# Transformer block: top-k indexed attention, S5 branch, gates and feed-forward layer

A Trainium2 kernel in Tile, and a series of changes to it. Each change is traced through the code, then its result is given.

The kernel projects a normalised input through weight tiles. Each fp32 operand is split into a high and a low `F32R` part, and `gemm` sums three matmul products per contraction block in a `pg` tile of PSUM (a `px` tile where `pool` is passed). The list `main` holds the projection jobs, and between them the generators `s5`, `idx` and `tkg` are advanced step by step: the S5 scan, the index scores summed into `sc`, and the top-k threshold search. Results that do not stay in SBUF go through DRAM tiles such as `qiscr`, `uscr`, `gscr` and `mascr`. Attention then runs as `scores` and `weighted` per query block and head group, interleaved with the gated branches, and `job_out` adds the residual before the feed-forward part. Semaphores and slots come from the tracked reads and writes of each tile, in the order in which the code issues them.

## The kernel

This version passes the check below. Parts that the changes do not touch are left out, as marked.

~~~python
import math
from contextlib import ExitStack
import concourse.bass as bass
import concourse.tile as tile
from concourse import mybir
from concourse._compat import with_exitstack
F32 = mybir.dt.float32
F32R = mybir.dt.float32r
I32 = mybir.dt.int32
BF16 = mybir.dt.bfloat16
AF = mybir.ActivationFunctionType
OP = mybir.AluOpType
AX = mybir.AxisListType
PSUM = bass.MemoryType.PSUM
P = 128
D = 1024
L = 1024
KT = 8
EPS = 1e-6
NEG = -1e30
TOPK = 256
NA = 4
QSCALE = 1.0 / math.sqrt(128.0)
TINY = 2.0 ** -126
LIM = -4.9999996974480125e+29
FFN = 2816
FT = FFN // P
T_KI, T_V, T_U, T_Q, T_QI, T_GA, T_GB, T_GLU, T_BRA, T_BRB, T_OUT, T_FFN = (
# ... lines 29 to 32 left out
SSV = 5
GPW = 4
YJ = 28
S5R = (2, 3, 3)
RAWT = None
LATE = (3, 2, 1, 0)
FP = (6, 7)
IDXR = (2, 3, 2, 2)
TK0 = 21
BRA1 = (2,)
BRB0 = 9
PGB = 4
BRB1 = 4
@with_exitstack
def block_kernel(ctx, tc, xT, gv, wk, wfo, rope, s5s, s5b, s5c, ldt, dsk, cst, cm, out):
    nc = tc.nc
    V, S, G, PE, SP = nc.vector, nc.scalar, nc.gpsimd, nc.tensor, nc.sync
    const = ctx.enter_context(tc.tile_pool(name="const", bufs=1))
    dram = ctx.enter_context(tc.tile_pool(name="dram", bufs=1, space=bass.MemoryType.DRAM))
    wp = ctx.enter_context(tc.tile_pool(name="wp", bufs=2))
    pg = ctx.enter_context(tc.tile_pool(name="pg", bufs=PGB, space=PSUM))
    px = ctx.enter_context(tc.tile_pool(name="px", bufs=8 - PGB, space=PSUM))
    gvt = const.tile([P, 3, KT], F32, name="gvt")
    S.dma_start(out=gvt, in_=gv)
    ones = const.tile([P, 1], F32, name="ones")
    V.memset(ones, 1.0)
    warm = const.tile([P, 1], F32, name="warm")
    S.activation(warm, ones, AF.Copy)
    ident = const.tile([P, P], F32, name="ident")
    S.dma_start(out=ident, in_=cst[0])
    def dm(eng, out, in_):
        eng.dma_start(out=out.bitcast(F32), in_=in_.bitcast(F32))
    def r32(ap):
        return ap.bitcast(F32)
    n_w, wx = [0], []
    def load_w(t, kt=KT, src=None, eng=None):
        raw = wp.tile([P, KT, P], F32, tag="raw", name="raw")
        SP.dma_start(out=raw[:, :kt], in_=wk[t] if src is None else src)
        pool = wx[0] if wx and n_w[0] % 3 == 2 else wp
        n_w[0] += 1
        hi = pool.tile([P, KT, P], F32R, tag="whi", name="whi")
        lo = pool.tile([P, KT, P], F32R, tag="wlo", name="wlo")
        (eng or S.copy)(hi[:, :kt], raw[:, :kt])
        V.tensor_tensor(lo[:, :kt], raw[:, :kt], r32(hi[:, :kt]), op=OP.subtract)
        return hi, lo
    POOLW = G.tensor_copy
    def rstd_bcast(pool, ss, dst, cols, keep=None, pool2=None):
        n = (cols.stop - cols.start) // P
        pp, tag = pool2 or (px, "x")
        sm = pp.tile([P, 512], F32, tag=tag, name="ssm")
# ... lines 83 to 85 left out
        v = pool.tile([P, 8], F32, tag="rs_v", name="rs_v")
        r = pool.tile([P, 8], F32, tag="rs_r", name="rs_r")
        t = pool.tile([P, 8], F32, tag="rs_t", name="rs_t")
# ... lines 89 to 99 left out
        for j0 in range(0, n, 4):
            w = min(4, n - j0)
            bc = pp.tile([P, 512], F32, tag=tag, name="bc")
            for j in range(w):
# ... lines 104 to 107 left out
    ALL = slice(0, L)
    HALVES = [H0, H1]
    off = [0]
    for i in range(2, 8):
        off.append(off[-1] + P * (i + 1))
    mp = tc.alloc_tile_pool(name="mp", bufs=1)
    sc = mp.tile([P, off[-1]], F32, name="sc")
    seg = lambda i: sc[:, off[i - 2]:off[i - 1]]
    rqi = mp.tile([P, KT], F32, name="rqi")
    rq = mp.tile([P, KT], F32, name="rq")
    nrq = mp.tile([P, KT], F32, name="nrq")
    cmz = mp.tile([P, 256], F32, name="cmz")
    V.memset(cmz[:, :P], 0.0)
    S.dma_start(out=cmz[:, P:], in_=cm)
    hp = tc.alloc_tile_pool(name="hp", bufs=1)
    h_hi = hp.tile([P, KT, L], F32R, name="h_hi")
    h_lo = hp.tile([P, KT, L], F32R, name="h_lo")
    rb = hp.tile([P, L], F32, name="rb")
    def head(first_w):
        with tc.tile_pool(name="xp", bufs=1, side="right") as xp:
            ss = [xp.tile([P, L], F32, name=f"ss{j}") for j in range(2)]
            ws = []
            for k in range(KT):
                x = (xp.tile([P, L], F32, tag="x", name="x", bufs=4) if k < 4 else
                     ep.tile([P, L], F32, tag=("eh", "el")[k % 2], name="x"))
                SP.dma_start(out=x, in_=xT[k * P:(k + 1) * P])
                if k < len(first_w):
                    ws.append(load_w(first_w[k]))
                g = gvt[:, 0, k:k + 1]
                S.activation(h_hi[:, k], x, AF.Copy, scale=g)
                V.scalar_tensor_tensor(h_lo[:, k], x, g, r32(h_hi[:, k]), op0=OP.mult, op1=OP.subtract)
                if k == 0:
# ... lines 140 to 149 left out
    kscr = dram.tile([2, 2, P, L], F32R, name="kscr")
    vscr = dram.tile([2, KT, P, 256], F32R, name="vscr")
    qscr = dram.tile([KT, P, 8, 2, P], F32R, name="qscr")
    qiscr = dram.tile([2, 64, 16, 768], F32R, name="qiscr")
    gscr = dram.tile([2, KT, P, L], F32, name="gscr")
    mascr = dram.tile([KT, P, L], F32, name="mascr")
    oscr = dram.tile([2, P, 8, 512], F32R, name="oscr")
    mscr = dram.tile([KT, P, 512], F32, name="mscr")
    x2scr = dram.tile([KT, P, L], F32, name="x2scr")
    hscr = dram.tile([FT, P, L], F32, name="hscr")
    uscr = [dram.tile([8, P, P], F32, name=f"uscr{b}") for b in range(8)]
    yscr = [dram.tile([P, 8, P], F32, name=f"yscr{b}") for b in range(8)]
    ep = tc.alloc_tile_pool(name="ep", bufs=2, side="right")
    tk = tc.alloc_tile_pool(name="tk", bufs=1, side="right")
    ip = tc.alloc_tile_pool(name="ip", bufs=1, side="right")
    ki1 = ip.tile([P, L], F32R, name="ki1")
    ki2 = ip.tile([P, L], F32R, name="ki2")
    wq = ip.tile([P, 6, 16], F32, name="wq")
    def split(hi, lo, src):
        S.copy(hi, src)
        V.tensor_tensor(lo, src, r32(hi), op=OP.subtract)
    def split_rb(hi, lo, ps, c):
        t = ep.tile([P, 512], F32, tag="et", name="et")[:, :c.stop - c.start]
        V.tensor_tensor(t, ps, rb[:, c], op=OP.mult)
        S.copy(hi, t)
        V.tensor_tensor(lo, t, r32(hi), op=OP.subtract)
        return t
    def gemm(ws, act, evac, chunks=HALVES, pool=None):
        hi, lo = ws
        for c in chunks:
            n = c.stop - c.start
            full = px.tile([P, 512], F32, tag="x", name="gx") if pool else pg.tile([P, 512], F32, tag="g", name="g")
            ps = full[:, :n]
            for k in range(KT):
                PE.matmul(ps, hi[:, k], act[0][:, k, c], start=(k == 0), stop=False)
                PE.matmul(ps, hi[:, k], act[1][:, k, c], start=False, stop=False)
                PE.matmul(ps, lo[:, k], act[0][:, k, c], start=False, stop=(k == KT - 1))
            evac(c, ps)
    H = (h_hi, h_lo)
    def hilo(width=L):
        hi = ep.tile([P, L], F32R, tag="eh", name="eh")
        lo = ep.tile([P, L], F32R, tag="el", name="el")
        return hi[:, :width], lo[:, :width]
    def table(tag, k, c):
        t = rp.tile([P, 512], F32, tag=tag, name=tag)[:, :c.stop - c.start]
        S.dma_start(out=t, in_=rope[k, :, c])
        return t
    def job_ki(ws):
        ra = rp.tile([P, L], F32, tag="t3", name="ra")
        def evac(c, ps):
            c0, s0 = table("t0", 0, c), table("t1", 1, c)
            G.tensor_tensor(c0, c0, rb[:, c], op=OP.mult)
            G.tensor_tensor(s0, s0, rb[:, c], op=OP.mult)
            xs = rp.tile([P, 512], F32, tag="t4", name="xs")
            V.tensor_tensor(ra[:, c], ps, c0, op=OP.mult)
            for q in range(4):
                o = q ^ 1
                S.copy(xs[32 * q:32 * q + 32], ps[32 * o:32 * o + 32])
            V.tensor_tensor(xs, xs, s0, op=OP.mult)
            V.tensor_tensor(ra[:, c], ra[:, c], xs, op=OP.add)
# ... lines 210 to 218 left out
    def job_kn(j, ws, pool=None):
        hi, lo = hilo()
        pw = px.tile([P, 512], F32, tag="x", name="pw") if j == 0 else None
        def evac(c, ps):
            t = split_rb(hi[:, c], lo[:, c], ps, c)
            if j == 0:
                for i in range(max(2, c.start // P), c.stop // P):
                    PE.transpose(pw[:, (i - 2) * 16:(i - 1) * 16], t[:16, i * P - c.start:(i + 1) * P - c.start],
                                 ident[:16, :16])
# ... lines 228 to 234 left out
        if j == 0:
            S.activation(wq.rearrange("p i h -> p (i h)"), pw[:, :96], AF.Copy, scale=0.25)
    def rope2(x1, x2, c, s):
        n = x1.shape[1]
        t1 = rp.tile([P, 512], F32, tag="t4", name="t1")[:, :n]
        t2 = rp.tile([P, 512], F32, tag="t5", name="t2")[:, :n]
        V.tensor_tensor(t1, x2, s, op=OP.mult)
        G.tensor_tensor(t2, x1, s, op=OP.mult)
        V.tensor_tensor(x1, x1, c, op=OP.mult)
        V.tensor_tensor(x1, x1, t1, op=OP.subtract)
        G.tensor_tensor(x2, x2, c, op=OP.mult)
        V.tensor_tensor(x2, x2, t2, op=OP.add)
    QC = [slice(256, 640), slice(640, 1024)]
    def heads_job(base, b1, b2, tab, chunks, w, t0, put):
        def jobs(b):
            xt = rp.tile([P, L], F32, tag=("t2" if b == b1 else "t3"), name="xt")[:, :w]
            gemm(load_w(base + b), H, lambda c, ps: S.copy(xt[:, c.start - t0:c.stop - t0], ps), chunks)
            state[b] = xt
            if b == b2:
                for c in chunks:
                    o = slice(c.start - t0, c.stop - t0)
                    rope2(state[b1][:, o], state[b2][:, o], table("t0", tab, c), table("t1", tab + 1, c))
                for bb in (b1, b2):
                    hi, lo = hilo(w)
                    split(hi, lo, state[bb])
                    put(bb, hi, lo)
        def plain(b):
            hi, lo = hilo(w)
            gemm(load_w(base + b), H,
                 lambda c, ps: split(hi[:, c.start - t0:c.stop - t0], lo[:, c.start - t0:c.stop - t0], ps), chunks)
            put(b, hi, lo)
        state = {}
        order = [b1, b2] + [b for b in range(8) if b not in (b1, b2)]
        return [(lambda b=b: jobs(b)) if b in (b1, b2) else (lambda b=b: plain(b)) for b in order]
    def put_qi(b, hi, lo):
        for part, t in ((0, hi), (1, lo)):
            dm(SP, qiscr[part, 8 * b:8 * b + 8].rearrange("d h t -> (d h) t"), t)
    def put_q(b, hi, lo):
        for part, t in ((0, hi), (1, lo)):
            dm(SP, qscr[:, 16 * b:16 * b + 16, :, part, :].rearrange("i d h t -> (d h) i t"),
               t.rearrange("p (i t) -> p i t", i=8))
    def job_u(b):
        o = ep.tile([P, L], F32, tag="eh", name="uo")
        ov = o.rearrange("p (s c) -> p s c", s=8)
        gemm(load_w(T_U + b), H,
             lambda c, ps: V.tensor_tensor(ov[:, :, c.start // 8:c.stop // 8], ps.rearrange("p (c s) -> p s c", s=8),
                                           rb[:, c].rearrange("p (c s) -> p s c", s=8), op=OP.mult))
        SP.dma_start(out=uscr[b].rearrange("s r c -> r s c"), in_=o.rearrange("p (s c) -> p s c", s=8))
    def job_gate(w, m):
        o = ep.tile([P, L], F32, tag="eh", name="go")
        gemm(load_w((T_GA, T_GB)[w] + m, eng=POOLW if 8 * w + m >= GPW else None), H, lambda c, ps: S.copy(o[:, c], ps))
        G.tensor_tensor(o, o, rb, op=OP.mult)
        SP.dma_start(out=gscr[w, m], in_=o)
    def job_v(d):
        o = ep.tile([P, L], F32, tag="eh", name="vo")
        gemm(load_w(T_V + d), H, lambda c, ps: V.tensor_tensor(o[:, c], ps, rb[:, c], op=OP.mult))
        hi, lo = hilo()
        for c in range(2):
            pv = px.tile([P, 512], F32, tag="x", name="pv")
            for j in range(4):
                PE.transpose(pv[:, j * P:(j + 1) * P], o[:, (4 * c + j) * P:(4 * c + j + 1) * P], ident)
            split(hi[:, c * 512:(c + 1) * 512], lo[:, c * 512:(c + 1) * 512], pv)
        for part, t in ((0, hi), (1, lo)):
            dm(SP, vscr[part, :, :, d * P:(d + 1) * P].rearrange("k p d -> p k d"),
               t.rearrange("p (k d) -> p k d", k=8))
    def pieces(i):
        nk = P * (i + 1)
        n = -(-nk // 512)
        w = nk // n
        return [slice(j * w, (j + 1) * w) for j in range(n)]
    def job_idx(h):
        st = ip.tile([P, 768], F32R, tag="st", name="st", bufs=2)
        dm(SP, st, qiscr[:, :, h].rearrange("a d t -> (a d) t"))
        for i in range(2, 8):
            for c in pieces(i):
                n = c.stop - c.start
                ps = px.tile([P, 512], F32, tag="x", name="ips")[:, :n]
                q = st[:, (i - 2) * P:(i - 1) * P]
                PE.matmul(ps, q, ki1[:, c], start=True, stop=False)
                PE.matmul(ps, q, ki2[:, c], start=False, stop=True)
                S.activation(ps, ps, AF.Relu, scale=rqi[:, i:i + 1])
                V.scalar_tensor_tensor(seg(i)[:, c], ps, wq[:, i - 2, h:h + 1], seg(i)[:, c],
                                       op0=OP.mult, op1=OP.add)
# ... lines 318 to 320 left out
    scp = tc.alloc_tile_pool(name="scp", bufs=1, side="right")
    GR = 64
    wr = scp.tile([P, GR, 9], F32, name="wr")
    wi = scp.tile([P, GR, 9], F32, name="wi")
    wfr = scp.tile([P, GR, 8], F32, name="wfr")
    wfs = scp.tile([P, GR, 8], F32, name="wfs")
    r8 = scp.tile([P, GR], F32, name="r8")
    qh = scp.tile([P, GR // 2], F32, name="qh")
    ql = scp.tile([P, GR // 2], F32, name="ql")
    cvec = scp.tile([P, P], F32, name="cvec")
    hpi = scp.tile([P, 1], F32, name="hpi")
    dk = scp.tile([16, GR], F32, name="dk")
    toep = [scp.tile([P, 4, P], F32, name=f"toep{j}") for j in range(2)]
    MAGIC = 12582912.0
    TWO_PI_S = 6.2831850
    def s5_consts():
        tp = sct
        n_t = [0]
        def T():
            n_t[0] += 1
            return tp.tile([P, GR], F32, name=f"c{n_t[0]}")
        ts = lambda o, a, s1, s2, o0, o1=None: V.tensor_scalar(o, a, s1, s2, op0=o0, **({"op1": o1} if o1 else {}))
        tt = lambda o, a, b, op: V.tensor_tensor(o, a, b, op=op)
        stt = lambda o, a, sc_, b, o0, o1: V.scalar_tensor_tensor(o, a, sc_, b, op0=o0, op1=o1)
        MU, AD, SU = OP.mult, OP.add, OP.subtract
        ai2 = tp.tile([P, 2, GR], F32, name="ai2")
# ... lines 347 to 355 left out
        def rnd(o, a, mul=1.0):
            ts(o, a, mul, MAGIC, MU, AD)
            ts(o, o, MAGIC, None, SU)
        def expm1_parts(x):
            n, r, q, e = T(), T(), T(), T()
            ei = tp.tile([P, GR], I32, name=f"ei{n_t[0]}")
            rnd(n, x, 1.4426950408889634)
            ts(n, n, -126.0, 127.0, OP.max, OP.min)
            stt(r, n, -0.693145751953125, x, MU, AD)
            stt(r, n, -1.42860682030941723e-6, r, MU, AD)
# ... lines 366 to 370 left out
            return q, ei.bitcast(F32)
        dt, x, th = T(), T(), T()
        q, p2 = expm1_parts(ld)
        stt(dt, q, 1.0, p2, AD, MU)
        tt(x, ar, dt, MU)
        tt(th, ai, dt, MU)
        q, p2 = expm1_parts(x)
        mag, em1 = T(), T()
# ... lines 379 to 381 left out
        n, r = T(), T()
        rnd(n, th, 1.0 / (2 * math.pi))
        stt(r, n, -6.28125, th, MU, AD)
        stt(r, n, -C2A, r, MU, AD)
# ... lines 386 to 413 left out
        u1 = tp.tile([P, GR, 4], F32, name="u1")
        u2 = tp.tile([P, GR, 4], F32, name="u2")
# ... lines 416 to 438 left out
        rh = tp.tile([P, GR], F32R, name="rh")
# ... lines 440 to 455 left out
    def s5_angles(b, sp):
        MU, AD, SU = OP.mult, OP.add, OP.subtract
        gt = G.tensor_tensor
        W = [P, 4, P]
        t1, t2 = [sp.tile(W, F32, tag=t, name=t) for t in ("t1", "t2")]
        t3 = sp.tile([P, 4, 9, 16], F32, tag="m2", name="t3").rearrange("p g s c -> p (g s c)")[:, :512]
# ... lines 462 to 468 left out
        gt(t1, t1, t2, op=AD)
        V.tensor_scalar(t1, t1, 0.5, -0.5, op0=OP.min, op1=OP.max)
        S.activation(t2, t1, AF.Abs)
        return t1, t2
    def s5_half(b, hf, sp, U, ang):
        g0 = b * 8 + hf * 4
        gs = slice(g0, g0 + 4)
        MU, AD, SU = OP.mult, OP.add, OP.subtract
        gt = G.tensor_tensor
        W = [P, 4, P]
        def T(tag, bufs=1):
            return sp.tile(W, F32, tag=tag, name=tag, bufs=bufs)
        bco = lambda t, e0, n: t[:, gs, e0:e0 + n, None].to_broadcast([P, 4, n, 16])
        bb = sp.tile([P, 2, 4, 16], F32, tag="bb", name="bb")
        cc = sp.tile([P, 2, 4, 16], F32, tag="cc", name="cc")
        SP.dma_start(out=bb, in_=s5b[:, :, gs])
        SP.dma_start(out=cc, in_=s5c[:, :, gs])
        V.tensor_scalar(cc[64:, 0], cc[64:, 0], -1.0, None, op0=MU)
        bx = lambda t, j, n: t[:, j, :, None, :].to_broadcast([P, 4, n, 16])
        m2 = sp.tile([P, 4, 9, 16], F32, tag="m2", name="m2")
        bt = sp.tile([P, 4, 8, 16], F32, tag="bt", name="bt")
# ... lines 490 to 492 left out
        ct1 = sp.tile([P, 4, 9, 16], F32, tag="ct1", name="ct1", bufs=2)
# ... lines 494 to 497 left out
        pt = px.tile(W, F32, tag="x", name="s5t")
# ... lines 499 to 501 left out
        pk = px.tile(W, F32, tag="x", name="s5k")
        for g in range(4):
            PE.matmul(pk[:16, g], bt[:, g, 7], ct1[:, g, 0:8], start=True, stop=True)
        kt = sp.tile([16, 4, P], F32, tag="kt", name="kt")
        dd = sp.tile([16, 4, 16], F32, tag="dd", name="dd")
# ... lines 507 to 516 left out
        for o, sg in ((0, 1.0), (64, -1.0)):
            S.activation(sn[o:o + 64], at_, AF.Sin, scale=sg * TWO_PI_S)
            S.activation(cs[o:o + 64], ab, AF.Sin, scale=-TWO_PI_S, bias=hpi[64 * hf:64 * hf + 64])
        yield
        pa = px.tile(W, F32, tag="x", name="s5a")
# ... lines 522 to 536 left out
        py = px.tile(W, F32, tag="x", name="s5y")
# ... lines 538 to 540 left out
        ys = sp.tile(W, F32, tag="ys", name="ys")
# ... lines 542 to 544 left out
    def s5_batch(b, sp):
        U = sp.tile([P, 8, P], F32, tag="U", name="U", bufs=1)
        SP.dma_start(out=U, in_=uscr[b].rearrange("s (ci g) c -> (s ci) g c", g=8))
        ang = s5_angles(b, sp)
        yield
        for hf in range(2):
            yield from s5_half(b, hf, sp, U, ang)
    def topk():
        bits = tk.tile([P, 6], I32, name="bits")
        cand = tk.tile([P, 6], I32, name="cand")
        cnt = tk.tile([P, 6], F32, name="cnt")
        thr = tk.tile([P, 6], F32, name="thr")
        msk = tk.tile([P, 6], I32, name="msk")
        lim = tk.tile([P, 6], F32, name="lim")
        junk = tk.tile([P, L], BF16, name="junk")
        junk2 = tk.tile([P, L], BF16, name="junk2")
        zero = tk.tile([P, 1], F32, name="zero")
# ... lines 562 to 564 left out
        def count_v(t, j, op=OP.is_ge):
            n = P * (j + 3)
            V.tensor_scalar(junk[:, :n], seg(j + 2), t[:, j:j + 1], None, op0=op, op1=OP.add,
                            accum_out=cnt[:, j:j + 1])
# ... lines 569 to 573 left out
        for k in range(30, -1, -1):
            V.tensor_scalar(cand, bits, 1 << k, None, op0=OP.bitwise_xor)
            for j in range(6):
                n = P * (j + 3)
                if j < NA:
                    S.activation(junk2[:, :n], seg(j + 2), AF.Sign, bias=cand.bitcast(F32)[:, j:j + 1], scale=-1.0,
                                 accum_out=cnt[:, j:j + 1])
                else:
# ... lines 582 to 601 left out
        for i in range(7, 1, -1):
            n = P * (i + 1)
            x, t = seg(i), thr[:, i - 2:i - 1]
            eq = ep.tile([P, L], F32, tag="eh", name="eq")
            pre = ep.tile([P, L], F32, tag="el", name="pre")
# ... lines 607 to 615 left out
    def job_glu(m, ya):
        def evac(c, ps):
            sg = ep.tile([P, 512], F32, tag="et", name="sg")
            t = ep.tile([P, 512], F32, tag="et", name="yt")
            S.activation(sg, ps, AF.Sigmoid)
            V.tensor_tensor(t, r32(y_hi[:, m, c]), r32(y_lo[:, m, c]), op=OP.add)
            V.tensor_tensor(t, t, sg, op=OP.mult)
            split(ya[0][:, m, c], ya[1][:, m, c], t)
        gemm(load_w(T_GLU + m, eng=POOLW), (y_hi, y_lo), evac)
    def gate_in(w, m, c):
        t = ep.tile([P, L], F32, tag="eh", name="gate")[:, :c.stop - c.start]
        SP.dma_start(out=t, in_=gscr[w, m, :, c])
        S.activation(t, t, AF.Sigmoid)
        return t
    def ksteps(ws, act, c, ps):
        hi, lo = ws
        for k in range(KT):
            PE.matmul(ps, hi[:, k], act[0][:, k, c], start=(k == 0), stop=False)
            PE.matmul(ps, hi[:, k], act[1][:, k, c], start=False, stop=False)
            PE.matmul(ps, lo[:, k], act[0][:, k, c], start=False, stop=(k == KT - 1))
            yield
    def branch_a(ya):
        nxt = load_w(T_BRA, eng=POOLW)
        for m in range(8):
            ws, gt_ = nxt, gate_in(0, m, ALL)
            for c in HALVES:
                ps = pg.tile([P, 512], F32, tag="g", name="g")
                yield from ksteps(ws, ya, c, ps)
                V.tensor_tensor(gt_[:, c], ps, gt_[:, c], op=OP.mult)
                if m < 7 and c is H0:
                    nxt = load_w(T_BRA + m + 1, eng=POOLW)
            SP.dma_start(out=mascr[m], in_=gt_)
    def branch_b(ob, c, put):
        nxt = load_w(T_BRB)
        for m in range(8):
            ws, gt_ = nxt, gate_in(1, m, c)
            ma = ep.tile([P, L], F32, tag="el", name="ma")[:, :512]
            SP.dma_start(out=ma, in_=mascr[m, :, c])
            if m < 7:
                nxt = load_w(T_BRB + m + 1)
            ps = pg.tile([P, 512], F32, tag="g", name="g")
            yield from ksteps(ws, ob, c, ps)
            V.tensor_tensor(gt_, ps, gt_, op=OP.mult)
            V.tensor_tensor(gt_, gt_, ma, op=OP.add)
            put(m, gt_)
    def scores(i, g, kk, at, pr):
        nk = P * (i + 1)
        q = at.tile([P, 4, 2, P], F32R, tag="q", name="q", bufs=2)
        dm(SP, q, qscr[i, :, 4 * g:4 * g + 4])
        mask = cmz[:, P * (1 - i):] if i < 2 else seg(i)
        mx = at.tile([P, 4, 4], F32, tag="mx", name="mx", bufs=2)
        for h in range(4):
            p = at.tile([P, L], F32, tag="p", name="p", bufs=8)
            pc = pieces(i)
            for n, c in enumerate(pc):
                ps = px.tile([P, 512], F32, tag="x", name="sps")[:, :c.stop - c.start]
                PE.matmul(ps, q[:, h, 0], kk[g][0][:, c], start=True, stop=False)
                PE.matmul(ps, q[:, h, 0], kk[g][1][:, c], start=False, stop=False)
                PE.matmul(ps, q[:, h, 1], kk[g][0][:, c], start=False, stop=True)
                V.tensor_tensor_reduce(p[:, c], ps, mask[:, c], scale=1.0,
                                       scalar=(-3e38 if n == 0 else mx[:, h, n - 1:n]),
                                       op0=OP.add, op1=OP.max, accum_out=mx[:, h, n:n + 1])
            n = len(pc)
            V.tensor_scalar(mx[:, h, 2:3], mx[:, h, n - 1:n], nrq[:, i:i + 1], None, op0=OP.mult)
            S.activation(p[:, :nk], p[:, :nk], AF.Exp, bias=mx[:, h, 2:3], scale=rq[:, i:i + 1],
                         accum_out=mx[:, h, 3:4])
            V.reciprocal(mx[:, h, 3:4], mx[:, h, 3:4])
            if h % 2 or i < 4:
                V.tensor_scalar(p[:, :nk], p[:, :nk], mx[:, h, 3:4], None, op0=OP.mult)
            else:
                S.activation(p[:, :nk], p[:, :nk], AF.Copy, scale=mx[:, h, 3:4])
            pr.append(p)
            yield
    def weighted(i, g, vv, at, pr, ob):
        def flip(kb):
            pt = pg.tile([P, 512], F32, tag="g", name="pt")
            for h in range(4):
                PE.transpose(pt[:, h * P:(h + 1) * P], pr[h][:, kb * P:(kb + 1) * P], ident)
            th = at.tile([P, 512], F32R, tag="th", name="th", bufs=2)
            tl = at.tile([P, 512], F32R, tag="tl", name="tl", bufs=2)
            split(th, tl, pt)
            return th, tl
        t = flip(0)
        po = pg.tile([P, 512], F32, tag="g", name="po")
        for kb in range(i + 1):
            nt = flip(kb + 1) if kb < i else None
            th, tl = t
            PE.matmul(po, vv[g][0][:, kb], th, start=(kb == 0), stop=False)
            PE.matmul(po, vv[g][1][:, kb], th, start=False, stop=False)
            PE.matmul(po, vv[g][0][:, kb], tl, start=False, stop=(kb == i))
            t = nt
            yield
        ov = po.rearrange("p (h t) -> p h t", h=4)
        if ob is None:
            sb = ep.tile([P, L], F32R, tag="el", name="sb")
            sh, sl = sb[:, :512], sb[:, 512:]
            split(sh, sl, po)
            for part, t in ((0, sh), (1, sl)):
                dm(SP, oscr[part, :, 4 * g:4 * g + 4, (i - 4) * P:(i - 3) * P],
                   t.rearrange("p (h t) -> p h t", h=4))
        else:
            split(ob[0][:, 4 * g:4 * g + 4, i * P:(i + 1) * P], ob[1][:, 4 * g:4 * g + 4, i * P:(i + 1) * P], ov)
    def attention(units, kk, vv, at, ob):
        prs = [[] for _ in units]
        yield from scores(*units[0], kk, at, prs[0])
        for n, (i, g) in enumerate(units):
            nx = scores(*units[n + 1], kk, at, prs[n + 1]) if n + 1 < len(units) else iter(())
            done = 0
            for kb, _ in enumerate(weighted(i, g, vv, at, prs[n], ob)):
                while done < 4 * (kb + 1) / (i + 1):
                    next(nx, None)
                    done += 1
                yield
    def job_out(m, c, mg, xg, ss):
        xt = ep.tile([P, L], F32, tag="eh", name="xt")[:, :512]
        SP.dma_start(out=xt, in_=xT[m * P:(m + 1) * P, c])
        ps = pg.tile([P, 512], F32, tag="g", name="g")
        drain(ksteps(load_w(T_OUT + m), mg, slice(0, 512), ps))
        t = ep.tile([P, 512], F32, tag="et", name="nt")
        V.tensor_tensor(t, ps, xt, op=OP.add)
        SP.dma_start(out=x2scr[m, :, c], in_=t)
        add_sq(t, ss[:, c], m == 0)
        S.activation(xg[:, m, c], t, AF.Copy, scale=gvt[:, 1, m:m + 1])
    def add_sq(x, ss, first, eng=None):
        if first:
            S.activation(ss, x, AF.Square)
        else:
            sq = ep.tile([P, L], F32, tag="el", name="sq")[:, :x.shape[1]]
            S.activation(sq, x, AF.Square)
            (eng or V).tensor_tensor(ss, ss, sq, op=OP.add)
    def hl(t, k, n=1):
        return t[:, k] if n == 1 else t[:, k:k + n].rearrange("p a b -> p (a b)")
    def ffn_pair(j, B, ft, sm, first, hook=None):
        ra, rw = [wp.tile([P, KT, P], F32, tag="raw", name="raw") if first or t == RAWT else
                  ft.tile([P, KT, P], F32, tag=t, name=t, bufs=2) for t in ("ra", "rw")]
# ... lines 751 to 753 left out
        s1, s2, s3, s4 = [sm.tile([P, 4, P], F32, tag=f"s{q}", name=f"s{q}") for q in range(1, 5)]
# ... lines 755 to 759 left out
        def mul(a, b):
            n = state["n"]
            if n % 2 == 0:
                state["w"] = (wp.tile([P, KT, P], F32R, tag="whi", name="whi"),
                              wp.tile([P, KT, P], F32R, tag="wlo", name="wlo"))
# ... lines 765 to 767 left out
            ps = (px, pg)[n % 2].tile([P, 512], F32, tag="xg"[n % 2], name="pm")
# ... lines 769 to 773 left out
        def T(tag):
            return ft.tile([P, 512], F32, tag=tag, name=tag, bufs=2)
        def add(o, a, b):
            V.tensor_tensor(o, a, b, op=OP.add)
            return o
        gate = ep.tile([P, L], F32, tag="eh", name="gate")
        hid = ep.tile([P, L], F32, tag="el", name="hid")
# ... lines 781 to 798 left out
    def drain(it):
        for _ in it:
            pass
    w0, w1 = head([T_KI, T_KI + 1])
    sct = tc.alloc_tile_pool(name="sct", bufs=1, side="right")
    rp = tc.alloc_tile_pool(name="rp", bufs=1, side="right")
# ... lines 805 to 807 left out
    job_u(0)
    qi = heads_job(T_QI, 0, 4, 4, QC, 768, 256, put_qi)
    qq = heads_job(T_Q, 0, 1, 2, HALVES, L, 0, put_q)
    for j in qi[:2] + qq[:2]:
        j()
    rp.release()
    s5_consts()
    sct.release()
    wx.append(tc.alloc_tile_pool(name="wx", bufs=1, side="right"))
    sp = tc.alloc_tile_pool(name="sp", bufs=1, side="right")
    U_ = [lambda b=b: job_u(b) for b in range(8)]
    q_ = qq[2:]
    main = qi[2:6] + U_[1:2] + qi[6:] + U_[2:3] + q_[:2] + U_[3:4] + q_[2:4] + U_[4:5] + q_[4:]
    gates = [lambda w=w, m=m: job_gate(w, m) for w in range(2) for m in range(8)]
    vs = [lambda d=d: job_v(d) for d in range(2)]
    main += U_[5:6] + vs[:1] + gates[:2] + U_[6:7] + vs[1:] + gates[2:4] + U_[7:] + gates[4:]
    def chain(*gs):
        for g in gs:
            yield from g
    s5 = chain(*[s5_batch(b, sp) for b in range(8)])
    idx = chain(*[job_idx(h) for h in range(16)])
    tkg = topk()
    G.memset(sc, 0.0)
    for i in range(2, 8):
        G.tensor_tensor(seg(i)[:, i * P:], seg(i)[:, i * P:], cmz[:, P:], op=OP.add)
    def gelu_in():
        for b in range(8):
            yl = ep.tile([P, 8, P], F32, tag="eh", name="yl")
            yg = ep.tile([P, P, 8], F32, tag="el", name="yg")
            SP.dma_start(out=yl, in_=yscr[b].rearrange("(s co) g c -> (co g) s c", s=8))
            S.activation(yg.rearrange("p c s -> p s c"), yl, AF.Gelu_apprx_tanh)
            split(y_hi[:, b], y_lo[:, b], yg.rearrange("p c s -> p (c s)"))
            yield
    yp = None
    for j, f in enumerate(main):
        f()
        for _ in range(S5R[j % 3]):
            next(s5, None) if j >= 2 else None
        for _ in range(IDXR[j % 4]):
            next(idx, None) if j >= 7 else None
        if j >= TK0:
            next(tkg, None)
            next(tkg, None) if j % 2 else None
        if j == YJ:
            drain(s5)
            drain(idx)
            sp.release()
            wx.pop().release()
            scp.release()
            ip.release()
            yp = tc.alloc_tile_pool(name="yp", bufs=1, side="right")
            y_hi = yp.tile([P, KT, L], F32R, name="y_hi")
            y_lo = yp.tile([P, KT, L], F32R, name="y_lo")
            gel = gelu_in()
        if j > YJ:
            next(gel, None)
    drain(gel)
    hp.release()
    yap = tc.alloc_tile_pool(name="yap", bufs=1)
    ya = (yap.tile([P, KT, L], F32R, name="ya_hi"), yap.tile([P, KT, L], F32R, name="ya_lo"))
    for m in range(8):
        job_glu(m, ya)
        next(tkg, None)
        next(tkg, None)
    drain(tkg)
    yp.release()
    tk.release()
    at = tc.alloc_tile_pool(name="at", bufs=1, side="right")
    for t_ in ("th", "tl"):
        at.tile([P, 512], F32R, tag=t_, name=t_, bufs=2)
    kk = [[at.tile([P, L], F32R, name=f"kk{g}{part}") for part in range(2)] for g in range(2)]
    vv = [[at.tile([P, KT, P], F32R, name=f"vv{g}{part}") for part in range(2)] for g in range(2)]
    bra = branch_a(ya)
    for _ in range(BRA0):
        next(bra, None)
    early = attention([(i, g) for i in (7, 6, 5, 4) for g in range(2)], kk, vv, at, None)
    def load_kv(g, t, scr):
        for part in range(2):
            dm(SP, t[g][part], scr(part))
    load_kv(0, kk, lambda part: kscr[part, 0])
    next(early)
    load_kv(0, vv, lambda part: vscr[part, :, :, :P].rearrange("k p d -> p k d"))
    load_kv(1, kk, lambda part: kscr[part, 1])
    load_kv(1, vv, lambda part: vscr[part, :, :, P:].rearrange("k p d -> p k d"))
    for n, _ in enumerate(early):
        for _ in range(BRA1[n % len(BRA1)]):
            next(bra, None)
    drain(bra)
    yap.release()
    op_ = tc.alloc_tile_pool(name="op", bufs=1)
    ob = (op_.tile([P, 8, L], F32R, name="o_hi"), op_.tile([P, 8, L], F32R, name="o_lo"))
    for h in range(0, 8, 4):
        for part in range(2):
            dm(SP, ob[part][:, h:h + 4, 512:], oscr[part, :, h:h + 4])
    brb = branch_b(ob, H1, lambda m, t: SP.dma_start(out=mscr[m], in_=t))
    for n, _ in enumerate(attention([(i, g) for i in LATE for g in range(2)], kk, vv, at, ob)):
        if n >= BRB0:
            for _ in range(BRB1):
                next(brb, None)
    drain(brb)
    at.release()
    mbp = tc.alloc_tile_pool(name="mbp", bufs=1, side="right")
    map_ = tc.alloc_tile_pool(name="map", bufs=1, side="right")
    def slot(key):
        return pools[key[:-1]].tile([P, KT, 512], F32R, tag="q" + key[-1], name=key)
    pools = {"mb": mbp, "ma": map_}
    mgB = (slot("mb0"), slot("mb1"))
    for m in range(8):
        t = ep.tile([P, 512], F32, tag="et", name="mt")
        SP.dma_start(out=t, in_=mscr[m])
        split(mgB[0][:, m], mgB[1][:, m], t)
    mgA = (slot("ma0"), slot("ma1"))
    drain(branch_b(ob, H0, lambda m, t: split(mgA[0][:, m], mgA[1][:, m], t)))
    op_.release()
    mp.release()
    xp2 = tc.alloc_tile_pool(name="xp2", bufs=1)
    ss = xp2.tile([P, L], F32, name="ss2")
    rb2 = xp2.tile([P, L], F32, name="rb2")
    cbp = pools["c"] = tc.alloc_tile_pool(name="cbp", bufs=1)
    sm = tc.alloc_tile_pool(name="sm", bufs=1)
    xgp = tc.alloc_tile_pool(name="xgp", bufs=1)
    xg = xgp.tile([P, KT, L], F32, name="xg")
    B = {"b22": slot("c0"), "t3": slot("c1"), "t2": slot("c2")}
    def put(key, k, x):
        split(B[key][:, k], B[key][:, 4 + k], x)
    for m in range(8):
        job_out(m, H1, mgB, xg, ss)
        if m >= 4:
# ... lines 936 to 938 left out
            put("t3", k, xg[:, k, H0])
    rstd_bcast(ep, ss, rb2, H1)
    B["b11"], B["t1"] = slot("mb0"), slot("mb1")
    for k in range(4):
# ... lines 943 to 957 left out
    ft = tc.alloc_tile_pool(name="ft", bufs=1)
    for j in range(FT):
        ffn_pair(j, B, ft, sm, j == 0, None if j else lambda: rstd_bcast(ep, ss, rb2, H0))
    KP, HM = 5, (slice(0, 512), slice(512, 1024))
    K1, K2, KT0 = 0, 2 * KP, 4 * KP
    RS = [r32(slot(key)) for key in ("mb0", "c2", "c1", "mb1", "c0")]
    map_.release()
    mq = tc.alloc_tile_pool(name="mq", bufs=1, side="right")
    ss0 = mq.tile([P, KT, 512], F32, tag="s0", name="s0")
    ss1, raw3 = [mq.tile([P, 2, 512], F32, tag=t, name=t) for t in ("s1", "raw3")]
    bh3, bl3 = [mq.tile([P, 2, 512], F32R, name=t) for t in ("bh3", "bl3")]
    def unit(blk, kp):
        u = KP * blk + kp
        return RS[u // 4][:, 2 * (u % 4):2 * (u % 4) + 2]
# ... lines 972 to 974 left out
    def paced(ins, queue):
        q = queues[queue]
        if q:
            tc.add_manual_dep(ins.ins, q[-1].ins.name,
                              mybir.DependencyInfo(mybir.DependencyClass.NoSync, mybir.DependencyReason.DATA),
                              reason="paced")
        q.append(ins)
    def load(out, in_):
        paced(SP.dma_start(out=out, in_=in_), "load")
    def hid_in(t, k0, kp, c):
        load(out=t[kp], in_=hscr[k0 + 2 * kp:k0 + 2 * kp + 2, :, c].rearrange("k p t -> p k t"))
    def w_in(t, k0, kp, mh):
        load(out=t, in_=wfo[k0 + 2 * kp:k0 + 2 * kp + 2, :, HM[mh]].rearrange("k p d -> p k d"))
    def two(t):
        return t.rearrange("p a b -> p (a b)").rearrange("p (a b) -> p a b", a=2)
    n_raw, n_st = [0], [0]
    def raw_w(k0, kp, mh):
        t = (raw3 if n_raw[0] % 3 == 2 else
             two(wp.tile([P, KT, P], F32, tag="raw", name="raw")))
        n_raw[0] += 1
        w_in(t, k0, kp, mh)
        return t
    def rings():
        n = n_st[0]
        n_st[0] += 1
        pool = wz[0] if n >= 3 and n % 3 == 2 else wp
        a = [two(pool.tile([P, KT, P], F32R, tag=t, name=t)) for t in ("whi", "wlo")]
        if n < 2:
            b = [two(ft.tile([P, KT, P], F32R, tag=t, name=t, bufs=2)) for t in ("ra", "rw")]
        elif n % 3 == 1:
            b = [bh3, bl3]
        else:
            b = [ep.tile([P, L], F32R, tag=t, name=t).rearrange("p (a b) -> p a b", a=2) for t in ("eh", "el")]
        return a, b
    def dve(o, a, b, op):
        paced(V.tensor_tensor(o, a, b, op=op), "dve")
    AD, SU = OP.add, OP.subtract
# ... lines 1012 to 1033 left out
    def prep(p, kp):
        a, b = ops_of(p, kp)
        (ah, al), (bh, bl) = rings()
        for hi, lo, x in ((bh, bl, b), (ah, al, a)):
            S.copy(hi, x)
            dve(lo, x, r32(hi), SU)
        return ah, al, bh, bl
    def bank(x):
        return [(px if x else pg).tile([P, 512], F32, tag="gx"[x], name="pm") for _ in range(4)]
    def product(ps, w, first, last, chained=False):
        ah, al, bh, bl = w
        for k in range(2):
            for m in range(4):
                d = slice(m * P, (m + 1) * P)
                st, en = first and k == 0, last and k == 1
                PE.matmul(ps[m], ah[:, k, d], bh[:, k], start=st and not chained, stop=False, skip_group_check=True)
                PE.matmul(ps[m], ah[:, k, d], bl[:, k], start=False, stop=False, skip_group_check=True)
                PE.matmul(ps[m], al[:, k, d], bh[:, k], start=False, stop=en, skip_group_check=True)
    def acc(m, c, ps):
        V.tensor_tensor(x2[m][:, c], ps, x2[m][:, c], op=OP.add)
    ORDER = (2, 1, 5, 6, 3, 7, 4)
    steps = [(p, kp) for p in ORDER for kp in range(KP)]
    ready, wz, x2 = [], [], []
    def ahead(n):
        while len(ready) < min(n, len(steps)):
            ready.append(prep(*steps[len(ready)]))
# ... lines 1060 to 1083 left out
    def tail_in(q):
        if q == 0:
            tact.append(slot("c0"))
            twt.append(mq.tile([P, KT, 512], F32R, tag="s0", name="tw"))
        raw = (wp.tile([P, KT, P], F32, tag="raw", name="raw") if q % 2 else
               mq.tile([P, 2, 512], F32, tag="s1", name="traw")).rearrange("p a b -> p (a b)")
        load(out=raw, in_=(hscr if q < 2 else wfo)[KT0 + q % 2])
        t = (tact if q < 2 else twt)[0]
        o = 2 * (q % 2)
        split(hl(t, o, 2), hl(t, 4 + o, 2), raw)
    def fout(c, m):
        ps = pg.tile([P, 512], F32, tag="g", name="g")[:, :c.stop - c.start]
        wt, ac = twt[0], tact[0]
        for k in range(2):
            wh, wl = [hl(wt, o + 2 * k, 2)[:, m * P:(m + 1) * P] for o in (0, 4)]
            ch, cl = [hl(ac, o + 2 * k, 2)[:, c] for o in (0, 4)]
            PE.matmul(ps, wh, ch, start=(k == 0), stop=False)
            PE.matmul(ps, wh, cl, start=False, stop=False)
            PE.matmul(ps, wl, ch, start=False, stop=(k == 1))
        acc(m, c, ps)
# ... lines 1104 to 1118 left out
    HB = (slice(0, 256), slice(256, 512))
    def tail(c, hook=None):
        for m in range(8):
            fout(c, m)
            add_sq(x2[m][:, c], ss[:, c], m == 0, G if c is H1 else None)
            if m == 4 and hook:
                hook()
# ... lines 1126 to 1129 left out
    xr = tc.alloc_tile_pool(name="xr", bufs=1)
    x2 += [xr.tile([P, L], F32, name=f"x2_{m}") for m in range(8)]
    wz.append(tc.alloc_tile_pool(name="wz", bufs=1))
    for t_ in ("whi", "wlo"):
        wz[0].tile([P, KT, P], F32R, tag=t_, name=t_)
    X1 = bank(1)
    Y = None
    pend = []
    for n, (p, kp) in enumerate(steps):
        if kp == 0:
            if p in (2, 5):
                Y = bank(0)
# ... lines 1142 to 1176 left out
_COLS = {"u": 0, "q": 1024, "k": 2048, "v": 2304, "qi": 2560, "ki": 3584, "wi": 3648, "ga": 3664, "gb": 4688}
def lay_out(inputs):
# ... lines 1179 to 1182 left out
    C = _COLS
# ... lines 1184 to 1206 left out
    def trig(half):
        inv = f(500000.0) ** (-np.arange(half, dtype=f) / f(half))
        ang = pos[None] * inv.astype(f)[:, None]
        return np.cos(ang).astype(f), np.sin(ang).astype(f)
# ... lines 1211 to 1233 left out
def kernel(**inputs):
# ... lines 1235 to 1239 left out
    aps = [nc.dram_tensor("in_" + n, v.shape, mybir.dt.from_np(v.dtype), kind="ExternalInput").ap()
           for n, v in arrays.items()]
    o = nc.dram_tensor("out_yT", (D, L), F32, kind="ExternalOutput").ap()
# ... lines 1243 to 1247 left out
~~~

## The check

Each version is built for the chip and then run in the instruction-level simulator with its race detector on. The run must end, and the outputs must be finite and agree with the reference within bounds. A version can fail by a data race (a PSUM bank conflict among them), a semaphore race, a deadlock, NaN or inf, wrong values, a read of memory that it has not written, or a refusal by the build. The simulator fills memory that was never written with NaN and refuses most reads of bytes that still belong to an earlier tile. Tile gives a tile its slot at its first write; tiles of one tag take their slots in the order in which the code first writes them, while other ready work may be reordered; a deadlock over slots is found when the kernel is built.

## Change 1, to the kernel above

~~~diff
--- before.py
+++ after.py
@@ -32,13 +32,13 @@
 BRA0 = 28
 SSV = 5
 GPW = 4
-YJ = 28
-S5R = (2, 3, 3)
+YJ = 26
+S5R = (3,)
 RAWT = None
 LATE = (3, 2, 1, 0)
 FP = (6, 7)
-IDXR = (2, 3, 2, 2)
-TK0 = 21
+IDXR = (2,)
+TK0 = 23
 BRA1 = (2,)
 BRB0 = 9
 PGB = 4
@@ -185,6 +185,9 @@
                 PE.matmul(ps, hi[:, k], act[1][:, k, c], start=False, stop=False)
                 PE.matmul(ps, lo[:, k], act[0][:, k, c], start=False, stop=(k == KT - 1))
             evac(c, ps)
+            if c is chunks[0] and between:
+                between[0]()
+    between = []
     H = (h_hi, h_lo)
     def hilo(width=L):
         hi = ep.tile([P, L], F32R, tag="eh", name="eh")
@@ -625,8 +628,10 @@
     def gate_in(w, m, c):
         t = ep.tile([P, L], F32, tag="eh", name="gate")[:, :c.stop - c.start]
         SP.dma_start(out=t, in_=gscr[w, m, :, c])
-        S.activation(t, t, AF.Sigmoid)
+        S.activation(t, t, AF.Tanh, scale=0.5)
         return t
+    def twice_gated(th, ps):
+        V.scalar_tensor_tensor(th, th, 1.0, ps, op0=OP.add, op1=OP.mult)
     def ksteps(ws, act, c, ps):
         hi, lo = ws
         for k in range(KT):
@@ -641,7 +646,7 @@
             for c in HALVES:
                 ps = pg.tile([P, 512], F32, tag="g", name="g")
                 yield from ksteps(ws, ya, c, ps)
-                V.tensor_tensor(gt_[:, c], ps, gt_[:, c], op=OP.mult)
+                twice_gated(gt_[:, c], ps)
                 if m < 7 and c is H0:
                     nxt = load_w(T_BRA + m + 1, eng=POOLW)
             SP.dma_start(out=mascr[m], in_=gt_)
@@ -655,7 +660,7 @@
                 nxt = load_w(T_BRB + m + 1)
             ps = pg.tile([P, 512], F32, tag="g", name="g")
             yield from ksteps(ws, ob, c, ps)
-            V.tensor_tensor(gt_, ps, gt_, op=OP.mult)
+            twice_gated(gt_, ps)
             V.tensor_tensor(gt_, gt_, ma, op=OP.add)
             put(m, gt_)
     def scores(i, g, kk, at, pr):
@@ -686,24 +691,26 @@
                 S.activation(p[:, :nk], p[:, :nk], AF.Copy, scale=mx[:, h, 3:4])
             pr.append(p)
             yield
+    n_fl = [0]
     def weighted(i, g, vv, at, pr, ob):
         def flip(kb):
             pt = pg.tile([P, 512], F32, tag="g", name="pt")
             for h in range(4):
                 PE.transpose(pt[:, h * P:(h + 1) * P], pr[h][:, kb * P:(kb + 1) * P], ident)
-            th = at.tile([P, 512], F32R, tag="th", name="th", bufs=2)
-            tl = at.tile([P, 512], F32R, tag="tl", name="tl", bufs=2)
+            n_fl[0] += 1
+            th, tl = ([at.tile([P, 512], F32R, tag=t, name=t, bufs=2) for t in ("th", "tl")] if n_fl[0] % 3 else
+                      [ep.tile([P, 512], F32R, tag="et", name=t) for t in ("th", "tl")])
             split(th, tl, pt)
             return th, tl
-        t = flip(0)
+        fl = [flip(kb) for kb in range(min(2, i + 1))]
         po = pg.tile([P, 512], F32, tag="g", name="po")
         for kb in range(i + 1):
-            nt = flip(kb + 1) if kb < i else None
-            th, tl = t
+            if kb + 2 <= i:
+                fl.append(flip(kb + 2))
+            th, tl = fl.pop(0)
             PE.matmul(po, vv[g][0][:, kb], th, start=(kb == 0), stop=False)
             PE.matmul(po, vv[g][1][:, kb], th, start=False, stop=False)
             PE.matmul(po, vv[g][0][:, kb], tl, start=False, stop=(kb == i))
-            t = nt
             yield
         ov = po.rearrange("p (h t) -> p h t", h=4)
         if ob is None:
@@ -732,7 +739,7 @@
         ps = pg.tile([P, 512], F32, tag="g", name="g")
         drain(ksteps(load_w(T_OUT + m), mg, slice(0, 512), ps))
         t = ep.tile([P, 512], F32, tag="et", name="nt")
-        V.tensor_tensor(t, ps, xt, op=OP.add)
+        V.scalar_tensor_tensor(t, ps, 0.5, xt, op0=OP.mult, op1=OP.add)
         SP.dma_start(out=x2scr[m, :, c], in_=t)
         add_sq(t, ss[:, c], m == 0)
         S.activation(xg[:, m, c], t, AF.Copy, scale=gvt[:, 1, m:m + 1])
@@ -817,10 +824,11 @@
     sp = tc.alloc_tile_pool(name="sp", bufs=1, side="right")
     U_ = [lambda b=b: job_u(b) for b in range(8)]
     q_ = qq[2:]
-    main = qi[2:6] + U_[1:2] + qi[6:] + U_[2:3] + q_[:2] + U_[3:4] + q_[2:4] + U_[4:5] + q_[4:]
+    main = qi[2:6] + U_[1:2] + qi[6:7] + U_[2:3] + qi[7:] + q_[:1] + U_[3:4] + q_[1:3] + U_[4:5] + q_[3:4] + U_[5:6]
+    main += q_[4:]
     gates = [lambda w=w, m=m: job_gate(w, m) for w in range(2) for m in range(8)]
     vs = [lambda d=d: job_v(d) for d in range(2)]
-    main += U_[5:6] + vs[:1] + gates[:2] + U_[6:7] + vs[1:] + gates[2:4] + U_[7:] + gates[4:]
+    main += U_[6:7] + vs[:1] + gates[:1] + U_[7:] + vs[1:] + gates[1:]
     def chain(*gs):
         for g in gs:
             yield from g
@@ -840,14 +848,15 @@
             yield
     yp = None
     for j, f in enumerate(main):
+        steps_ = [s5] * (S5R[j % len(S5R)] if j >= 2 else 0)
+        steps_ += [idx] * (IDXR[j % len(IDXR)] if j >= 7 else 0)
+        steps_ += [tkg] * (2 if j >= TK0 else 0)
+        first, second = steps_[::2], steps_[1::2]
+        between[:] = [lambda: [next(g, None) for g in first]]
         f()
-        for _ in range(S5R[j % 3]):
-            next(s5, None) if j >= 2 else None
-        for _ in range(IDXR[j % 4]):
-            next(idx, None) if j >= 7 else None
-        if j >= TK0:
-            next(tkg, None)
-            next(tkg, None) if j % 2 else None
+        between.clear()
+        for g in second:
+            next(g, None)
         if j == YJ:
             drain(s5)
             drain(idx)
~~~

The change runs `s5`, `idx` and `tkg` steps between the two chunks of a `gemm`, reorders `main` and its pacing constants, prepares `flip` two blocks ahead with part of its tiles in `ep`, and gates by tanh. Two things are to be checked: whether every block of `qiscr` is written by `put_qi` before `job_idx` loads it, and whether `sc` holds every head's sum before `topk` reads it.

The block order that `heads_job` gives `qi` is 0, 4, 1, 2, 3, 5, 6, 7, so `qi[7]` is `plain(7)`. Its `put(b, hi, lo)` writes `qiscr[part, 56:64]` after its `gemm` has returned. The new `main` puts `qi[2:6]` at jobs 0 to 3, `U_[1:2]` at 4, `qi[6:7]` at 5, `U_[2:3]` at 6 and `qi[7:]` at 7. Job 7 is also the first with `j >= 7`. Its `steps_` is three `s5` and two `idx`, and `steps_[::2]` is `s5`, `s5`, `idx`.

`gemm` calls `between[0]()` after chunk `QC[0]`. That `idx` call starts `job_idx(0)`, which loads `qiscr[:, :, h]` into `st` before chunk `QC[1]` and before `put_qi` for block 7. Rows 0 to 55 have earlier stores to wait for. Rows 56 to 63 of both parts have none, so the load fetches DRAM that was never written, which holds NaN.

`tkg` first advances at `TK0 = 23`, sixteen jobs later, so the order of `sc` and `topk` no longer decides. Outside the simulator the load would fetch whatever those bytes held before.

Verdict: it produces NaN or inf.

Result: the version produced NaN or inf.

~~~text
NonfiniteError: qiscr_96 has 12288 nan elements, 12.5%
~~~

## Change 2, to the kernel above

~~~diff
--- before.py
+++ after.py
@@ -31,13 +31,15 @@
 I2PH, I2PL = 0.15911865234375, 3.629074853961356e-05
 BRA0 = 28
 SSV = 5
+AIN = 3
 GPW = 4
 YJ = 28
 S5R = (2, 3, 3)
+VPOS = 0
 RAWT = None
 LATE = (3, 2, 1, 0)
 FP = (6, 7)
-IDXR = (2, 3, 2, 2)
+IDXR = (3, 3, 3, 3)
 TK0 = 21
 BRA1 = (2,)
 BRB0 = 9
~~~

The change adds the constants `AIN` and `VPOS` and sets every entry of `IDXR` to 3, so `idx` advances three steps in each job from the eighth on. Two things are to be checked: whether all of `qiscr` is written before `job_idx` loads it at the new pace, and whether the `px` tiles of `job_idx` and `s5_half` can still obtain slots in the order in which they are first written.

`qi[:2]` runs ahead of the loop and puts blocks 0 and 4 when `b == b2`. In `main`, `qi[2:6]` are jobs 0 to 3, `U_[1:2]` is job 4 and `qi[6:]` are jobs 5 and 6. All sixteen stores of `put_qi` are thus issued by the end of job 6. `idx` first advances after `f()` of job 7. `IDXR` sets only how many calls follow there, so every load of `qiscr[:, :, h]` stands behind all the stores in code and depends on them.

`px` has `8 - PGB` = 4 slots. In `job_idx` a tile `ps` is written by two matmuls and read by `S.activation` and `V.scalar_tensor_tensor` before the next `ps` is requested, and these readers need nothing from later code. `S5R` is unchanged, so `s5_half` pauses at each job's end with the same `px` tiles open as in the kernel above, where two or three `idx` calls already find a slot there. A third call takes its tiles one at a time, each in space that the preceding reader gives back. The circle needed for a deadlock does not form.

Verdict: it passes the check.

Result: the version passed the check.

## Change 3, to the kernel above

~~~diff
--- before.py
+++ after.py
@@ -703,7 +703,6 @@
             PE.matmul(po, vv[g][0][:, kb], th, start=(kb == 0), stop=False)
             PE.matmul(po, vv[g][1][:, kb], th, start=False, stop=False)
             PE.matmul(po, vv[g][0][:, kb], tl, start=False, stop=(kb == i))
-            t = nt
             yield
         ov = po.rearrange("p (h t) -> p h t", h=4)
         if ob is None:
~~~

The change removes the line `t = nt` from the block loop of `weighted`. Two things are to be checked: whether the `th` and `tl` read by the matmuls of block `kb` hold the transposed probabilities of that block, and whether each `th` and `tl` slot has had its last read before a later `flip` needs it.

`t = flip(0)` is assigned before the loop, `nt = flip(kb + 1) if kb < i else None` makes the following pair, and `th, tl = t` unpacks what the matmuls read. With `t = nt` gone, `t` is bound once per unit. At every `kb` the three matmuls therefore combine `vv[g][0][:, kb]` and `vv[g][1][:, kb]` with the transposed probabilities of key block 0. For `i = 7`, seven of the eight value blocks get the weights of another block; only `i = 0` stays right.

`th` and `tl` have two slots each. The pair of `flip(0)` is now read until `kb = i` and keeps one slot of each tag. A later pair is last touched by the `V.tensor_tensor` in its own `split`, so these pairs pass one after another through the second slot, and no wait closes on itself.

The `th` and `tl` bytes that the matmuls read were written by `split` and the `vv` bytes by `load_kv`, so the sums are finite. `po` holds wrong sums, which go into `oscr` or `ob` and through `branch_b` to the output.

Verdict: it gives wrong values.

Result: the version gave wrong values.

~~~text
output 0 (1, 1024, 1024): relative error 1.130e+00 (under 2e-2 is asked for); farthest at (0, 957, 487): 8.91296672821045 for -8.875626564025879
~~~

## Change 4, to the kernel above

~~~diff
--- before.py
+++ after.py
@@ -185,6 +185,9 @@
                 PE.matmul(ps, hi[:, k], act[1][:, k, c], start=False, stop=False)
                 PE.matmul(ps, lo[:, k], act[0][:, k, c], start=False, stop=(k == KT - 1))
             evac(c, ps)
+            if c is chunks[0] and between:
+                between[0]()
+    between = []
     H = (h_hi, h_lo)
     def hilo(width=L):
         hi = ep.tile([P, L], F32R, tag="eh", name="eh")
@@ -625,8 +628,10 @@
     def gate_in(w, m, c):
         t = ep.tile([P, L], F32, tag="eh", name="gate")[:, :c.stop - c.start]
         SP.dma_start(out=t, in_=gscr[w, m, :, c])
-        S.activation(t, t, AF.Sigmoid)
+        S.activation(t, t, AF.Tanh, scale=0.5)
         return t
+    def twice_gated(th, ps):
+        V.scalar_tensor_tensor(th, th, 1.0, ps, op0=OP.add, op1=OP.mult)
     def ksteps(ws, act, c, ps):
         hi, lo = ws
         for k in range(KT):
@@ -655,7 +660,7 @@
                 nxt = load_w(T_BRB + m + 1)
             ps = pg.tile([P, 512], F32, tag="g", name="g")
             yield from ksteps(ws, ob, c, ps)
-            V.tensor_tensor(gt_, ps, gt_, op=OP.mult)
+            twice_gated(gt_, ps)
             V.tensor_tensor(gt_, gt_, ma, op=OP.add)
             put(m, gt_)
     def scores(i, g, kk, at, pr):
@@ -686,24 +691,26 @@
                 S.activation(p[:, :nk], p[:, :nk], AF.Copy, scale=mx[:, h, 3:4])
             pr.append(p)
             yield
+    n_fl = [0]
     def weighted(i, g, vv, at, pr, ob):
         def flip(kb):
             pt = pg.tile([P, 512], F32, tag="g", name="pt")
             for h in range(4):
                 PE.transpose(pt[:, h * P:(h + 1) * P], pr[h][:, kb * P:(kb + 1) * P], ident)
-            th = at.tile([P, 512], F32R, tag="th", name="th", bufs=2)
-            tl = at.tile([P, 512], F32R, tag="tl", name="tl", bufs=2)
+            n_fl[0] += 1
+            th, tl = ([at.tile([P, 512], F32R, tag=t, name=t, bufs=2) for t in ("th", "tl")] if n_fl[0] % 3 else
+                      [ep.tile([P, 512], F32R, tag="et", name=t) for t in ("th", "tl")])
             split(th, tl, pt)
             return th, tl
-        t = flip(0)
+        fl = [flip(kb) for kb in range(min(2, i + 1))]
         po = pg.tile([P, 512], F32, tag="g", name="po")
         for kb in range(i + 1):
-            nt = flip(kb + 1) if kb < i else None
-            th, tl = t
+            if kb + 2 <= i:
+                fl.append(flip(kb + 2))
+            th, tl = fl.pop(0)
             PE.matmul(po, vv[g][0][:, kb], th, start=(kb == 0), stop=False)
             PE.matmul(po, vv[g][1][:, kb], th, start=False, stop=False)
             PE.matmul(po, vv[g][0][:, kb], tl, start=False, stop=(kb == i))
-            t = nt
             yield
         ov = po.rearrange("p (h t) -> p h t", h=4)
         if ob is None:
@@ -732,7 +739,7 @@
         ps = pg.tile([P, 512], F32, tag="g", name="g")
         drain(ksteps(load_w(T_OUT + m), mg, slice(0, 512), ps))
         t = ep.tile([P, 512], F32, tag="et", name="nt")
-        V.tensor_tensor(t, ps, xt, op=OP.add)
+        V.scalar_tensor_tensor(t, ps, 0.5, xt, op0=OP.mult, op1=OP.add)
         SP.dma_start(out=x2scr[m, :, c], in_=t)
         add_sq(t, ss[:, c], m == 0)
         S.activation(xg[:, m, c], t, AF.Copy, scale=gvt[:, 1, m:m + 1])
@@ -840,14 +847,15 @@
             yield
     yp = None
     for j, f in enumerate(main):
+        steps_ = [s5] * (S5R[j % len(S5R)] if j >= 2 else 0)
+        steps_ += [idx] * (IDXR[j % len(IDXR)] if j >= 7 else 0)
+        steps_ += [tkg] * (1 + j % 2 if j >= TK0 else 0)
+        first, second = steps_[::2], steps_[1::2]
+        between[:] = [lambda: [next(g, None) for g in first]]
         f()
-        for _ in range(S5R[j % 3]):
-            next(s5, None) if j >= 2 else None
-        for _ in range(IDXR[j % 4]):
-            next(idx, None) if j >= 7 else None
-        if j >= TK0:
-            next(tkg, None)
-            next(tkg, None) if j % 2 else None
+        between.clear()
+        for g in second:
+            next(g, None)
         if j == YJ:
             drain(s5)
             drain(idx)
~~~

The change runs background steps between `gemm` chunks, prepares `flip` two blocks ahead, and replaces the sigmoid in `gate_in` by a tanh of half the argument, with `twice_gated` in `branch_b` and a factor 0.5 in `job_out`. Two things are to be checked: whether `uscr[b]` is written before `s5_batch` loads it, and whether `mascr` and `branch_b`'s product carry the same factor that `job_out` removes.

`job_u(0)` runs before the loop, and `main` has `U_[1:2]` to `U_[7:]` at jobs 4, 7, 10, 13, 16, 20 and 24. The hook keeps the number and order of a job's `s5` calls, so a load could overtake only the `job_u(b)` of its own job. When those jobs end, `S5R` has allowed 8, 16, 24, 32, 40, 51 and 61 calls. In the kernel above 59 calls precede job 24, so seven batches of Y yields need 7Y + 1 > 59 and Y is at least 9. Batch b then begins no earlier than call 9b + 1, that is 10, 19, up to 64, behind its job.

`gate_in` now returns tanh(x/2), which is 2s - 1 for the sigmoid s. `twice_gated` in `branch_b` gives 2sB. `branch_a` still has `V.tensor_tensor(gt_[:, c], ps, gt_[:, c], op=OP.mult)`, so `mascr` holds (2s - 1)A.

`branch_b` adds the two and `job_out` halves their projection: sB + sA - A/2 enters it. Every merged element lacks A/2, and the output is wrong.

Verdict: it gives wrong values.

Result: the version gave wrong values.

~~~text
output 0 (1, 1024, 1024): relative error 4.240e-01 (under 2e-2 is asked for); farthest at (0, 139, 321): -0.43552708625793457 for 6.321962833404541
~~~

## Change 5, to the kernel above

~~~diff
--- before.py
+++ after.py
@@ -686,24 +686,26 @@
                 S.activation(p[:, :nk], p[:, :nk], AF.Copy, scale=mx[:, h, 3:4])
             pr.append(p)
             yield
+    n_fl = [0]
     def weighted(i, g, vv, at, pr, ob):
         def flip(kb):
             pt = pg.tile([P, 512], F32, tag="g", name="pt")
             for h in range(4):
                 PE.transpose(pt[:, h * P:(h + 1) * P], pr[h][:, kb * P:(kb + 1) * P], ident)
-            th = at.tile([P, 512], F32R, tag="th", name="th", bufs=2)
-            tl = at.tile([P, 512], F32R, tag="tl", name="tl", bufs=2)
+            n_fl[0] += 1
+            th, tl = ([at.tile([P, 512], F32R, tag=t, name=t, bufs=2) for t in ("th", "tl")] if n_fl[0] % 3 else
+                      [ep.tile([P, 512], F32R, tag="et", name=t) for t in ("th", "tl")])
             split(th, tl, pt)
             return th, tl
-        t = flip(0)
+        fl = [flip(kb) for kb in range(min(2, i + 1))]
         po = pg.tile([P, 512], F32, tag="g", name="po")
         for kb in range(i + 1):
-            nt = flip(kb + 1) if kb < i else None
-            th, tl = t
+            if kb + 2 <= i:
+                fl.append(flip(kb + 2))
+            th, tl = fl.pop(0)
             PE.matmul(po, vv[g][0][:, kb], th, start=(kb == 0), stop=False)
             PE.matmul(po, vv[g][1][:, kb], th, start=False, stop=False)
             PE.matmul(po, vv[g][0][:, kb], tl, start=False, stop=(kb == i))
-            t = nt
             yield
         ov = po.rearrange("p (h t) -> p h t", h=4)
         if ob is None:
~~~

The change makes `weighted` prepare transposed blocks two ahead through the list `fl`, with every third `th` and `tl` pair taken from the `et` tag of `ep`. Two things are to be checked: whether each `th`, `tl` and `et` slot is free of pending reads when a later `flip` writes it, and whether the `pg` tiles `pt`, `po` and `ps` can obtain their four slots in first-write order.

At iteration `kb` the list holds the pairs of blocks `kb` and `kb + 1` when `flip(kb + 2)` is issued; block `kb - 1` was read by matmuls issued earlier. So three pairs are live. `n_fl[0] % 3` sends two of any three consecutive flips to `th` and `tl`, which have two slots each, and one to `et`, where `ep` has `bufs=2` for its two tiles. Every new pair thus replaces one that is already consumed. The count runs on across units, and `attention` finishes one `weighted` before it starts the next. `gate_in`, `branch_a` and `branch_b`, which run beside it, take `eh` and `el` from `ep`, not `et`.

`pg` has `PGB = 4` slots. For `i` of at least 3 the first writes come as `pt` 0, `pt` 1, `pt` 2, `po`, `pt` 3. Each `pt` is read out by its own `split`, which waits only for slots that earlier code frees. Across a `yield` only `po` and one `ps` of a branch stay open, so a new `pt` is the third tile. Every slot wait points back to earlier code, and `fl.pop(0)` hands out block `kb`.

Verdict: it passes the check.

Result: the version passed the check.

## Change 6, on top of change 5

~~~diff
--- before.py
+++ after.py
@@ -625,8 +625,10 @@
     def gate_in(w, m, c):
         t = ep.tile([P, L], F32, tag="eh", name="gate")[:, :c.stop - c.start]
         SP.dma_start(out=t, in_=gscr[w, m, :, c])
-        S.activation(t, t, AF.Sigmoid)
+        S.activation(t, t, AF.Tanh, scale=0.5)
         return t
+    def twice_gated(th, ps):
+        V.scalar_tensor_tensor(th, th, 1.0, ps, op0=OP.add, op1=OP.mult)
     def ksteps(ws, act, c, ps):
         hi, lo = ws
         for k in range(KT):
@@ -641,7 +643,7 @@
             for c in HALVES:
                 ps = pg.tile([P, 512], F32, tag="g", name="g")
                 yield from ksteps(ws, ya, c, ps)
-                V.tensor_tensor(gt_[:, c], ps, gt_[:, c], op=OP.mult)
+                twice_gated(gt_[:, c], ps)
                 if m < 7 and c is H0:
                     nxt = load_w(T_BRA + m + 1, eng=POOLW)
             SP.dma_start(out=mascr[m], in_=gt_)
@@ -655,7 +657,7 @@
                 nxt = load_w(T_BRB + m + 1)
             ps = pg.tile([P, 512], F32, tag="g", name="g")
             yield from ksteps(ws, ob, c, ps)
-            V.tensor_tensor(gt_, ps, gt_, op=OP.mult)
+            twice_gated(gt_, ps)
             V.tensor_tensor(gt_, gt_, ma, op=OP.add)
             put(m, gt_)
     def scores(i, g, kk, at, pr):
@@ -734,7 +736,7 @@
         ps = pg.tile([P, 512], F32, tag="g", name="g")
         drain(ksteps(load_w(T_OUT + m), mg, slice(0, 512), ps))
         t = ep.tile([P, 512], F32, tag="et", name="nt")
-        V.tensor_tensor(t, ps, xt, op=OP.add)
+        V.scalar_tensor_tensor(t, ps, 0.5, xt, op0=OP.mult, op1=OP.add)
         SP.dma_start(out=x2scr[m, :, c], in_=t)
         add_sq(t, ss[:, c], m == 0)
         S.activation(xg[:, m, c], t, AF.Copy, scale=gvt[:, 1, m:m + 1])
~~~

The change computes the gates as a tanh of half the argument, multiplies by that value plus one in `twice_gated`, and scales the output product by 0.5 in `job_out`. Two things are to be checked: whether every consumer of `gate_in` applies `twice_gated`, so that both branches carry the factor two, and whether everything formed from `mascr` and `mscr` passes through the 0.5 in `job_out` exactly once.

The Trainium skill, "ScalarE: Activation LUTs", gives an activation as func(scale * in + bias), so `gate_in` now returns tanh(x/2) = 2s - 1, where s is the sigmoid. Its callers are `branch_a` and `branch_b`. `branch_a` applies `twice_gated` once to each half of its 1024 columns, and `branch_b` once to its 512. The instruction computes (th + 1.0) * ps, which is 2s times the product, and only `ps` of its two tensors lies in PSUM. Both branches carry the factor two.

`mascr[m]` holds 2sA. `branch_b` adds it to 2sB, and the sum reaches `mgB` through `mscr`, `mt` and `split`, and `mgA` through `split` alone. `job_out` takes `mgB` as `mg`; the use of `mgA` is among the lines left out, and `job_out` is the only printed place that projects by `T_OUT`. That projection is linear, so `ps` is twice the wanted product.

`V.scalar_tensor_tensor(t, ps, 0.5, xt, op0=OP.mult, op1=OP.add)` halves `ps` once and leaves the residual `xt` whole. `x2scr`, `ss` and `xg` are formed from `t`, after the halving, and doubling or halving is exact in binary floating point.

Verdict: it passes the check.

Result: the version passed the check.

## Change 7, on top of change 6

~~~diff
--- before.py
+++ after.py
@@ -185,6 +185,9 @@
                 PE.matmul(ps, hi[:, k], act[1][:, k, c], start=False, stop=False)
                 PE.matmul(ps, lo[:, k], act[0][:, k, c], start=False, stop=(k == KT - 1))
             evac(c, ps)
+            if c is chunks[0] and between:
+                between[0]()
+    between = []
     H = (h_hi, h_lo)
     def hilo(width=L):
         hi = ep.tile([P, L], F32R, tag="eh", name="eh")
@@ -844,14 +847,15 @@
             yield
     yp = None
     for j, f in enumerate(main):
+        steps_ = [s5] * (S5R[j % len(S5R)] if j >= 2 else 0)
+        steps_ += [idx] * (IDXR[j % len(IDXR)] if j >= 7 else 0)
+        steps_ += [tkg] * (1 + j % 2 if j >= TK0 else 0)
+        first, second = steps_[::2], steps_[1::2]
+        between[:] = [lambda: [next(g, None) for g in first]]
         f()
-        for _ in range(S5R[j % 3]):
-            next(s5, None) if j >= 2 else None
-        for _ in range(IDXR[j % 4]):
-            next(idx, None) if j >= 7 else None
-        if j >= TK0:
-            next(tkg, None)
-            next(tkg, None) if j % 2 else None
+        between.clear()
+        for g in second:
+            next(g, None)
         if j == YJ:
             drain(s5)
             drain(idx)
~~~

The change adds a hook `between` to `gemm` and issues every other step of `s5`, `idx` and `tkg` after a job's first chunk, with the remaining steps after the job. Two things are to be checked: whether `job_u(b)` has written `uscr[b]` before `s5_batch` loads it, and whether all `job_idx` sums into `sc` are issued before `topk` first reads it.

Each job in `main` calls `gemm` once, so the hook fires once, and a job's calls keep their number. A load of `uscr[b]` could overtake only the `job_u(b)` of its own job. Those are jobs 4, 7, 10, 13, 16, 20 and 24, and `S5R` has allowed 8, 16, 24, 32, 40, 51 and 61 `s5` calls when they end. The passing version it starts from makes 59 calls before job 24, so with Y yields per batch 7Y + 1 > 59 and Y is at least 9. Batch b begins no earlier than call 9b + 1: 10, 19, 28, 37, 46, 55 and 64, each behind its job.

`IDXR` gives 31 `idx` calls in jobs 7 to 20. In job 21 `first` is `s5`, `idx`, `idx`, `tkg`, so 33 calls precede the first `tkg` step. The version it starts from makes 34. Sixteen heads with three yields each would need 48 and would leave that version searching an unfinished `sc`, so a head has at most two, and 33 calls run the last head to its end. `sc` is complete before `topk` starts.

Verdict: it passes the check.

Result: the version passed the check.
